# A change to a kernel

A Trainium2 kernel in raw Bass. Each change is traced through the code before it is run; then its result is given, and at the end why.

## The inputs

From the reference program:

~~~python
D_MODEL = 1024
BATCH = 1
SEQ = 1024
DEPTH = 2
CHUNK = 64
N_META = 16
N_HEADS_A = 8
HEAD_DIM = 64
D_A = N_HEADS_A * HEAD_DIM
N_IDX_HEADS = 8
IDX_DIM = HEAD_DIM
TOPK_MAX = 256
POOL_WINDOWS = (2, 4, 8, 16)
N_POOL_GROUPS = len(POOL_WINDOWS)
D_B = D_MODEL // 2
POOL_GROUP_DIM = D_B // N_POOL_GROUPS
Q_BLOCK = 128
ROPE_THETA = 10000.0
EPS = 1e-6
NEG_INF = -1e30
IN_WIDTHS = (D_A, HEAD_DIM, HEAD_DIM, D_A, D_B, D_B, N_IDX_HEADS * IDX_DIM, IDX_DIM, N_IDX_HEADS, 2 * D_MODEL)
D_IN = sum(IN_WIDTHS)
DEPTH_2 = 1
GRID_W = 64
NA_HEADS = 8
NA_KH_MAX = 8
NA_KW = 16
NA_WIDTH = NA_HEADS * HEAD_DIM
SWA_Q_HEADS = 8
SWA_KV_HEADS = 2
SWA_WINDOW = 128
SWA_BLOCK = 128
SWA_Q_WIDTH = SWA_Q_HEADS * HEAD_DIM
SWA_KV_WIDTH = SWA_KV_HEADS * HEAD_DIM
ROPE_THETA_2 = 500000.0
ROPE_DIM = HEAD_DIM // 4
D_FF = 4 * D_MODEL
IN_WIDTH = 3 * NA_WIDTH + SWA_Q_WIDTH + 2 * SWA_KV_WIDTH + 2 * D_MODEL
DEEPNORM_ALPHA = (2.0 * DEPTH_2) ** 0.25
LN_EPS = 1e-5
MASK_VALUE = -1e30
def setup_inputs(seed=0):
    out = dict(first_inputs(seed))
    for name, value in second_inputs(seed + 1).items():
        if name != "x":
            out[name + "_2"] = value
    return out
def setup_inputs(seed=0):
    import zlib
    import numpy as np
    out = dict(_drawn_inputs(seed))
    spreads = {}
    factors = {'meta_tokens': 3.588,
     'q_norm_gain': 8.0,
     'k_norm_gain': 8.0,
     'pool_b': 6.192,
     'ln0_b_2': 2.797,
     'b_in_2': 8.0,
     'na_rpb_2': 8.0,
     'swa_sink_2': 8.0,
     'w_branch_na_2': 3.879,
     'w_branch_swa_2': 4.924,
     'w_out_2': 3.046,
     'b_out_2': 3.352,
     'ln1_b_2': 2.782,
     'b_ff1_2': 7.003,
     'b_ff2_2': 3.33,
     'ln2_b_2': 2.794}
    for name, (base, spread) in spreads.items():
        noise = np.random.default_rng([zlib.crc32(name.encode()), seed]).standard_normal(out[name].shape)
        drawn = base * np.exp(spread * noise) if base else spread * noise
        out[name] = jnp.asarray(drawn.astype(out[name].dtype))
    for name, factor in factors.items():
        out[name] = (out[name] * factor).astype(out[name].dtype)
    return out
~~~

## The kernel

This version passes the check below. Parts that the changes do not touch are left out, as marked.

~~~python
from contextlib import ExitStack
import numpy as np
import concourse.bass as bass
from concourse import mybir
F32 = mybir.dt.float32
F32R = mybir.dt.float32r
ALU = mybir.AluOpType
ACT = mybir.ActivationFunctionType
P = 128
D = 1024
KC = D // P
SEQ = 1024
META = 16
T = SEQ + META
TP = 1044
PIECE1 = TP // 3
DEPTH = 2
HEADS, HD = 8, 64
CHUNK, TOPK = 64, 256
NQ = SEQ // P
WINDOWS = (2, 4, 8, 16)
EPS, LN_EPS = 1e-6, 1e-5
# ... lines 23 to 28 left out
BANK = 512
SCALE = HD ** -0.5
IDX_SCALE = (HEADS ** -0.5) * (HD ** -0.5)
Q0, K0, GA0, U0, GB0, QI0, KI0, MG0 = 0, 512, 640, 1152, 1664, 2176, 2688, 2760
# ... lines 33 to 40 left out
SCORE_COLS = _at
class Signals:
# ... lines 43 to 50 left out
    def inc(self, name, *key, by=1):
        s = self.sem(name)
        self.count[name] += by
        assert (name, *key) not in self.seen, (name, key)
        self.seen[(name, *key)] = self.count[name]
        return s, by
    def dma(self, name, *key):
        return self.inc(name, *key, by=16)
    def at(self, name, *key):
        if self.known is not None:
            return self.sem(name), self.known[(name, *key)]
        return self.sem(name), 1
def program(nc, a, known):
    ctx = ExitStack()
    with ctx:
        S = Signals(ctx, nc, known)
        def sb(name, shape, dt=F32, into=ctx):
            return into.enter_context(nc.sbuf_tensor(name, shape, dt))
        ident = sb("ident", [P, P])
# ... lines 70 to 74 left out
        qk_gain = sb("qk_gain", [P, DEPTH, 2])
# ... lines 76 to 95 left out
        tm = sb("tm", [P, 4, TP])
        H = sb("H", [P, 2, KC, TP], F32R)
        X = sb("X", [P, KC, TP])
        QS = sb("QS", [P, KC, TP], F32R)
        KK = sb("KK", [P, 2, TP], F32R)
        V = sb("V", [P, 9, HD])
        SC = sb("SC", [P, SCORE_COLS])
        def over(first, names):
            out, at = [], first
            for name, shape, dt in names:
                at = -(-at // 32) * 32
                out.append(nc.alloc_sbuf_tensor_at(name, shape, dt, offset=at))
                at += 4 * int(np.prod(shape[1:]))
            return out
        x_at, chunk = nc.sbuf_base - 4 * (2 * KC * TP + 2 * TP + 9 * HD + SCORE_COLS), 4 * TP
# ... lines 111 to 116 stand in the diff
        Q2, K2, V2, bias_e, bias_i, colmask, rowmask, swmask, trig2 = over(z_at, [
            ("Q2", [P, 2, SEQ], F32R), ("K2", [P, 2, 2, SEQ], F32R), ("V2", [P, NQ, P], F32),
            ("bias_e", [P, 2, 14, GRID], F32), ("bias_i", [P, 2, 9, GRID], F32), ("colmask", [P, 14, GRID], F32),
# ... lines 120 to 123 left out
        big = [ctx.enter_context(nc.psum_tensor(f"big{i}", [P, 3 * BANK], F32)) for i in range(2)]
        small = [ctx.enter_context(nc.psum_tensor(f"small{i}", [P, BANK], F32)) for i in range(2)]
# ... lines 126 to 130 left out
        sg_d = dram("silu_scratch", [4, P, TP])
# ... lines 132 to 135 left out
        def ps3(s, rows=slice(0, P)):
            return big[s][rows, :].rearrange("p (b n) -> p b n", b=3)[:, :, 0:PIECE1]
        def v3(ap):
            return ap.rearrange("p (b n) -> p b n", b=3)
        def ps2(s, rows=slice(0, P)):
            return big[s][rows, 0:SEQ]
        pieces1 = [(i * BANK, i * PIECE1, PIECE1) for i in range(3)]
        pieces2 = [(i * BANK, i * BANK, BANK) for i in range(2)]
        loads = []
        def wsrc(w, l, col, n, rows):
            return w[l][:, col:col + n].rearrange("(k p) n -> p k n", p=P), n, rows
        for l in range(DEPTH):
# ... lines 148 to 160 stand in the diff
                loads.append((("yb", l, m), *wsrc(a["w_branch_b"], l, m * P, P, 4)))
            for m in range(8):
                loads.append((("ma", l, m), *wsrc(a["w_in"], l, MG0 + m * P, P, 8)))
# ... lines 164 to 244 left out
        score_units = [(c, hh, j) for c in range(4) for hh in range(2) for j in range(1, NQ)]
# ... lines 246 to 259 left out
                out += [(k[0], 1, k[1]) for k in kts if k[1] < P]
            return out
        def square_sums(key, cols):
# ... lines 263 to 268 stand in the diff
        def _(sp):
            consts = [(ident[:], a["c_ident"]), (rot1[:], a["c_rot1"]), (rot2[:], a["c_rot2"]),
                      (headmean[:], a["c_headmean"]), (allmean[:], a["c_allmean"]),
# ... lines 272 to 288 left out
            for i, (dst, src) in enumerate(consts):
                sp.dma_start(dst, src, allow_slow_non_contiguous=True).then_inc(*S.dma("constants", i))
# ... lines 291 to 300 left out
        def _(pe):
            free = {0: None, 1: None}
            turn = [0]
            def claim(key, emptied_by):
                s = psum_of[key] = turn[0] % 2
                turn[0] += 1
                if free[s] is not None:
                    for e in free[s]:
                        pe.wait_ge(*S.at(*e))
                free[s] = emptied_by
                return s
            def project(job, rhs, pieces, emptied_by, parts=None):
                n = nload[job]
                _, _, cols, rows = loads[n]
                s = claim(job, emptied_by)
                pe.wait_ge(*S.at("weight_lo", n))
                w = [wsp[:, n % 2, part, :].rearrange("p (k n) -> p k n", k=KC) for part in range(2)]
                mm = None
                for k in range(rows):
                    if parts is not None:
                        pe.wait_ge(*S.at(*parts(k)))
                    for i, (wp, xp) in enumerate(((0, 0), (0, 1), (1, 0))):
                        for o, t0, width in pieces:
                            mm = pe.matmul(big[s][0:cols, o:o + width], w[wp][:, k, 0:cols],
                                           rhs(xp, k)[:, t0:t0 + width],
                                           start=(k == 0 and i == 0), stop=(k == rows - 1 and i == 2))
                mm.then_inc(*S.inc("projected", job))
            def plain(name, key, lhsT, rhs_list, pieces, emptied_by, waits, rows=P):
                s = claim((name, *key), emptied_by)
                mm = None
# ... lines 331 to 338 left out
            def attention(units):
                def scores(u):
                    if u["i"] >= 1 and u is not units[0]:
                        pe.wait_ge(*S.at("masked", u["i"] - 1))
                    mm = None
                    for part in range(2):
                        for o, w, k in u["k"][part]:
                            mm = pe.matmul(big[0][:, o:o + w], u["q"], k, start=(part == 0), stop=(part == 1))
                    mm.then_inc(*S.inc("logits", u["i"]))
                def transposes(u, prev):
# ... lines 349 to 352 left out
                    for kt, rows, _ in u["kts"]:
                        mm = pe.transpose(big[1][:, kt * P:(kt + 1) * P], Pb[:, u["i"] % 2, kt * P:(kt + 1) * P],
                                          ident[:])
                    mm.then_inc(*S.inc("turned", u["i"]))
                def values(u, index):
# ... lines 358 to 363 left out
                    for i, (kt, rows, v) in enumerate(u["kts"]):
                        mm = pe.matmul(small[u["hh"]][:, 0:HD], PT[0:rows, u["i"] % 2, kt, :], v,
# ... lines 366 to 389 left out
            for j in range(NQ + 1):
# ... lines 391 to 393 left out
                for c in range(KC):
                    mm = pe.transpose(big[s][:, c * P:c * P + rows], tm[0:rows, j % 2, c * P:(c + 1) * P],
                                      ident[0:rows, 0:rows])
                mm.then_inc(*S.inc("x_transposed", j))
            hi_lo = lambda buf: (lambda part, k: buf[:, part, k, :])
            halves = lambda buf: (lambda part, k: buf[:, 4 * part + k, :])
            for l in range(DEPTH):
                plain("mean_square", (l,), allmean[:], square_sums(("rms", l), slice(0, TP)), pieces1,
                      [("variance", "rms", l)], [("square_sum", "rms", l, 6), ("square_sum_odd", "rms", l, 7)])
                def head_norm_and_rotate(key, y, rows, sq):
                    if sq is not None:
                        plain("head_square", key, headmean[0:rows, 0:rows], [sq], pieces1,
# ... lines 406 to 412 stand in the diff
                                (lambda k: ("normed_lo", "rms", l, k)) if c == 0 else None)
# ... lines 414 to 419 stand in the diff
                pe.wait_ge(*S.at("w_copied", l))
                for j in range(1, NQ):
# ... lines 422 to 431 stand in the diff
                        for j in range(1, NQ):
                            n = visible(j)
                            s = claim(("index", l, c, hh, j), [("relued", l, c, hh, j)])
                            for part in range(2):
                                for o in range(0, n, BANK):
                                    w = min(BANK, n - o)
                                    mm = pe.matmul(big[s][:, o:o + w],
# ... lines 439 to 461 stand in the diff
                            (lambda k: ("pool_lo", l, k)) if m == 0 else None)
                for m in range(8):
                    project(("ma", l, m), hi_lo(H), pieces1, [("ma_sigmoid", l, m)])
                pe.wait_ge(*S.at("q_stacked", "q", l, 3))
                pe.wait_ge(*S.at("k_split", "k", l))
                pe.wait_ge(*S.at("v_ready", l))
# ... lines 468 to 483 left out
            def turn_values(what, c):
                s = claim(("v", what, c), [("v_ready", what, c)])
                pe.wait_ge(*S.at("v_biased", what, c))
                for kt in range(NQ):
                    mm = pe.transpose(big[s][:, kt * P:(kt + 1) * P], tm[:, (c + 1) % 2, kt * P:(kt + 1) * P], ident[:])
# ... lines 489 to 533 left out
            for t in range(NQ):
                s = claim(("final", t), [("out_copied", t)])
                pe.wait_ge(*S.at("ln_normed", 2, KC - 1))
                for c in range(KC):
# ... lines 538 to 544 stand in the diff
                if n >= 2:
                    act.wait_ge(*S.at("projected", loads[n - 2][0]))
                act.wait_ge(*S.at(f"weights{n % RAW}", n))
# ... lines 548 to 550 left out
        def act_attention(act, units, per_chunk, chunk_done):
            for k in range(len(units) + 4):
                if k < len(units):
# ... lines 554 to 559 left out
                    act.activation(Pb[:, i % 2, 0:u["n"]], Lb[:, i % 2, 0:u["n"]], ACT.Exp, bias=negmax[:, i % 4:i % 4 + 1],
                                   scale=SCALE, accum_out=rowsum[:, i % 4:i % 4 + 1]).then_inc(*S.inc("exped", i))
# ... lines 562 to 581 left out
        def _(act):
            weight_hi(act, 0)
            weight_hi(act, 1)
            def after(job):
                weight_hi(act, nload[job] + 2)
# ... lines 587 to 593 stand in the diff
                    act.activation(pool_bs[:, l, i:i + 1], pool_b[:, l, i:i + 1], ACT.Copy,
                                   scale=pool_s[:, l, i:i + 1]).then_inc(*S.inc("pool_bias", l, i))
            act.activation(sink[:, 1, :], sink[:, 0, :], ACT.Copy, scale=1.0 / SCALE).then_inc(*S.inc("sink8"))
            for j in range(NQ + 1):
                act.wait_ge(*S.at("x_transposed", j))
                t0, rows = (0, META) if j == 0 else (META + (j - 1) * P, P)
                act.activation(X[:, :, t0:t0 + rows],
                               big[j % 2][:, 0:KC * P].rearrange("p (k n) -> p k n", k=KC)[:, :, 0:rows],
                               ACT.Copy).then_inc(*S.inc("x_turned", j))
            def split_hi(name, key, dst, src, waits):
                for w in waits:
                    act.wait_ge(*S.at(*w))
                act.activation(dst, src, ACT.Copy).then_inc(*S.inc(name, *key))
            def square(key, c, x, cols, waits):
# ... lines 608 to 612 left out
                act.activation(dst, x, ACT.Square).then_inc(*S.inc("squared", *key, c))
            for l in range(DEPTH):
                for c in range(KC):
                    if l == 0:
                        waits = [("x_turned", NQ), ("x_padded",)]
                    else:
                        act.wait_ge(*S.at("residual", l - 1, c))
                        after(("out", l - 1, c))
                        waits = [("mix_lo", l - 1, 4 + c)] if 2 <= c < 4 else []
                    square(("rms", l), c, X[:, c, :], slice(0, TP), waits)
# ... lines 623 to 629 stand in the diff
                        part = slice(hh * HD, (hh + 1) * HD)
                        act.activation(dst[part, k + hh, :], src[part], ACT.Copy)\
                            .then_inc(*S.inc("q_hi", name, *key, hh))
                def split_k(name, key, src, dst_lo, dst_hi):
                    act.wait_ge(*S.at("roped", name, *key))
                    for half, dst in enumerate((dst_lo, dst_hi)):
                        act.activation(dst, src, ACT.Copy).then_inc(*S.inc("k_hi", name, *key, half))
                for c in range(5):
                    if c < 4:
                        s, x, y = psum_of[("q", l, c)], sc4[2 * (c % 2)], sc4[2 * (c % 2) + 1]
                        act.wait_ge(*S.at("projected", ("q", l, c)))
                        if c >= 2:
                            act.wait_ge(*S.at("q_stacked", "q", l, c - 2))
                        act.activation(v3(x), ps3(s), ACT.Square).then_inc(*S.inc("head_squared", "q", l, c))
                        act.activation(v3(y), ps3(s), ACT.Copy, scale=qk_gain[:, l, 0:1])\
                            .then_inc(*S.inc("raw_copied", "q", l, c))
# ... lines 646 to 649 left out
                s, lo64 = psum_of[("ki", l)], slice(0, HD)
                act.wait_ge(*S.at("projected", ("ki", l)))
                act.activation(v3(tm[lo64, 3, :]), ps3(s, lo64), ACT.Copy).then_inc(*S.inc("raw_copied", "ki", l))
# ... lines 653 to 723 stand in the diff
                    act.activation(v3(tm[:, m % 2, :]), ps3(psum_of[("mb", l, m)]), ACT.Sigmoid)\
                        .then_inc(*S.inc("mb_sigmoid", l, m))
                    after(("mb", l, m))
                    act.wait_ge(*S.at("projected", ("yb", l, m)))
# ... lines 728 to 732 left out
                for m in range(8):
                    act.wait_ge(*S.at("projected", ("ma", l, m)))
# ... lines 735 to 738 left out
                    act.dma_start(ga_d[m], tm[:, m % 2, :]).then_inc(*S.dma(f"ma_out{m % 2}", l, m))
# ... lines 740 to 748 left out
            def ln(i, c0, waits):
# ... lines 750 to 860 left out
        def _(pool):
            def lo_part(ins, name, *key):
                ins.then_inc(*S.inc(name, *key))
            def subtract(name, key, dst, src, hi, waits):
                for w in waits:
                    pool.wait_ge(*S.at(*w))
                pool.tensor_tensor(dst, src, hi.bitcast(F32), ALU.subtract).then_inc(*S.inc(name, *key))
            def weight_lo(n):
                if n < len(loads):
                    _, _, cols, rows = loads[n]
# ... lines 871 to 873 left out
            def after(job):
                weight_lo(nload[job] + 2)
# ... lines 876 to 896 left out
            def times_cos(key, dst, src, trig, waits):
                for w in waits:
                    pool.wait_ge(*S.at(*w))
                pool.tensor_tensor(dst, src, trig, ALU.mult).then_inc(*S.inc("times_cos", *key))
            def add_square(key, cols, c):
# ... lines 902 to 904 left out
                pool.tensor_tensor(total, total, tm[:, 1, cols], ALU.add).then_inc(*S.inc("square_sum_odd", *key, c))
            lo64 = slice(0, HD)
            for l in range(DEPTH):
                for c in range(3, KC if l == 0 else 0, 2):
                    add_square(("rms", l), slice(0, TP), c)
                for c in range(KC):
                    subtract("normed_lo", ("rms", l, c), H[:, 1, c, :], tm[:, 1 + c % 2, :], H[:, 0, c, :],
                             [("normed_hi", "rms", l, c)])
                x_read = [("normed", "rms", l, KC - 1), ("x_saved", l - 1, 7) if l else ("x_stored",)]
# ... lines 914 to 920 stand in the diff
                    if c >= 1:
                        x, y = sc4[2 * ((c - 1) % 2)], sc4[2 * ((c - 1) % 2) + 1]
                        times_cos(("q", l, c - 1), x, y, trig1[:, 0, :],
                                  [("raw_copied", "q", l, c - 1), ("head_square", "q", l, c - 1)])
# ... lines 925 to 942 stand in the diff
                        pool.tensor_copy(dst[:, 0:d], src[:, 0:d]).then_inc(*S.inc("window_edge", l, g, d))
                        pool.tensor_tensor(dst[:, d:TP], src[:, d:TP], src[:, 0:TP - d], ALU.add)\
# ... lines 945 to 947 left out
                        src, d, slot = dst, 2 * d, 3 - slot
                    pool.tensor_tensor(src[:, 0:16], src[:, 0:16], edge[:, g, :], ALU.mult)\
                        .then_inc(*S.inc("window_count", l, g))
                    pool.wait_ge(*S.at("window_count", l, g))
                    pool.tensor_scalar(src, src, 1.0 / w, None, ALU.mult).then_inc(*S.inc("window_mean", l, g))
# ... lines 953 to 964 stand in the diff
                    after(("yb", l, m))
                    pool.wait_ge(*S.at("mb_sigmoid", l, m))
                    pool.wait_ge(*S.at("yb_copied", l, m))
                    y = tm[:, 2 + m % 2, :]
                    pool.tensor_tensor(y, y, tm[:, m % 2, :], ALU.mult).then_inc(*S.inc("yb_gated", l, m))
# ... lines 970 to 1009 left out
            def ln(i, c0):
# ... lines 1011 to 1086 left out
        def _(dve):
            steps = [0]
            def step(ins):
                steps[0] += 1
                ins.then_inc(*S.inc("vector_step", steps[0]))
                dve.wait_ge(*S.at("vector_step", steps[0]))
            def wait(*events):
# ... lines 1094 to 1100 stand in the diff
                wait(("rooted", *key))
                step(dve.reciprocal(out, rt))
                step(dve.tensor_tensor(rt, va, out, ALU.mult))
                step(dve.scalar_tensor_tensor(rt, rt, -0.5, out, ALU.mult, ALU.mult))
                dve.scalar_tensor_tensor(out, rt, 1.5, out, ALU.add, ALU.mult).then_inc(*S.inc("rstd", *key))
                wait(("rstd", *key))
            def rotate(key, x, y, src, sin, last=None):
                wait(("rotated", *key), ("times_cos", *key))
                dve.tensor_tensor(y, src, sin, ALU.mult).then_inc(*S.inc("rot_times_sin", *key))
                wait(("rot_times_sin", *key))
            def stack_q(name, key, src, dst):
                for hh in range(2):
                    own, other = slice(hh * HD, (hh + 1) * HD), slice((1 - hh) * HD, (2 - hh) * HD)
                    wait(("q_hi", name, *key, hh))
                    dve.tensor_tensor(dst(hh, other), src[own], dst(hh, own).bitcast(F32), ALU.subtract)\
                        .then_inc(*(S.inc("q_stacked", name, *key) if hh else S.inc("q_stacking", name, *key)))
            def split_k(name, l, src):
                wait(("k_hi", name, l, 1))
                for half in range(2):
                    dve.tensor_tensor(KK[half * HD:(half + 1) * HD, 1, :], src, KK[0:HD, 0, :].bitcast(F32), ALU.subtract)\
                        .then_inc(*(S.inc("k_split", name, l) if half else S.inc("k_splitting", name, l)))
            def attention(units, mask_waits, gate):
                for k in range(len(units) + 3):
                    if k < len(units):
# ... lines 1125 to 1129 left out
                        dve.tensor_tensor_reduce(out=Lb[:, i % 2, 0:u["n"]], in0=big[0][:, 0:u["n"]], in1=u["mask"],
                                                 scale=1.0, scalar=start, op0=ALU.add, op1=ALU.max,
# ... lines 1132 to 1139 left out
                    if 2 <= k <= len(units) + 1:
                        u, i = units[k - 2], units[k - 2]["i"]
                        s, slot = rowsum[:, i % 4:i % 4 + 1], (k - 2) // 2 % 2
# ... lines 1143 to 1149 left out
                        dve.tensor_scalar(Ob[:, slot, u["hh"] * HD:(u["hh"] + 1) * HD],
                                          small[u["hh"]][:, 0:HD],
                                          rowinv[:, i % 4:i % 4 + 1], None, ALU.mult).then_inc(*S.inc("normed_out", i))
            def add_square(key, cols, c):
                total = square_sums(key, cols)[0]
                wait(("squared", *key, c), ("square_sum", *key, c - 2) if c > 2 else ("squared", *key, 0))
                dve.tensor_tensor(total, total, tm[:, 0, cols], ALU.add).then_inc(*S.inc("square_sum", *key, c))
            def sum_x(i, c, x, event):
                if c >= 1:
                    total = square_sums(("ln", i), slice(0, SEQ))[0]
                    wait(event(c), ("x_sum", i, c - 1) if c > 1 else event(0))
                    dve.tensor_tensor(total, total if c > 1 else x(0), x(c), ALU.add).then_inc(*S.inc("x_sum", i, c))
            X0 = lambda c: X[:, c, META:META + SEQ]
            X2 = lambda c: X[:, c, 0:SEQ]
            dve.memset(X[:, :, T:TP], 0.0).then_inc(*S.inc("x_padded"))
            lo64 = slice(0, HD)
            for l in range(DEPTH):
# ... lines 1167 to 1169 left out
                rstd(("rms", l), ("mean_square", l), ps3(psum_of[("mean_square", l)]), EPS)
                for c in range(KC):
                    if c >= 2:
# ... lines 1173 to 1179 stand in the diff
                    rstd(("head", "q", l, c), ("head_square", "q", l, c), ps3(psum_of[("head_square", "q", l, c)]), EPS)
                    rotate(("q", l, c), x, v3(y), ps3(psum_of[("rotated", "q", l, c)]), v3(trig1[:, 1, :]))
                    step(dve.tensor_tensor(x, x, y, ALU.add))
                    dve.tensor_tensor(x, x, tm[:, 2, :], ALU.mult).then_inc(*S.inc("roped", "q", l, c))
                    stack_q("q", (l, c), x, lambda hh, rows: QS[rows, 2 * c + hh, :])
                rotate(("ki", l), None, v3(tm[lo64, 3, :]), ps3(psum_of[("rotated", "ki", l)], lo64), v3(trig1[lo64, 1, :]))
# ... lines 1186 to 1192 stand in the diff
                    dve.tensor_tensor(tm[:, 2, :], tm[:, 2, :], tm[:, 3, :], ALU.add)\
                        .then_inc(*S.inc("roped", "qi", l, c))
                    stack_q("qi", (l, c), tm[:, 2, :], lambda hh, rows: QIPB[rows, 2 * (c % 2) + hh, :])
                    for hh in range(2):
                        for j in range(1, NQ):
# ... lines 1198 to 1201 left out
                            if h == 0:
                                ins = dve.tensor_scalar(sc, r, w, None, ALU.mult)
                            else:
                                wait(("score_added", l, *score_units[nrelu - (NQ - 1)]))
# ... lines 1206 to 1211 stand in the diff
                    dve.memset(hidden[j], NEG).then_inc(*S.inc("hidden_keys", l, j))
                rounds = [(r, j) for r in range(TOPK // 8) for j in range(1, NQ)]
                for x in range(len(rounds) + 1):
# ... lines 1215 to 1218 left out
                            .then_inc(*S.inc("eight", l, r, j))
                    if x >= 1:
                        r, j = rounds[x - 1]
# ... lines 1222 to 1236 stand in the diff
                    dve.tensor_scalar(sc, sc, TAKEN / 2, NEG, ALU.is_gt, ALU.mult).then_inc(*S.inc("mask_made", l, j))
                for j in range(1, NQ):
                    wait(("mask_made", l, j))
                    dve.memset(hidden[j], NEG).then_inc(*S.inc("mask_ready", l, j))
                def gate(u, bank):
                    c, slot = u["c"], tm[:, 2 + u["c"] % 2, :]
                    if u["q0"] == 0:
                        wait((f"silu_in{c % 2}", l, c), ("attn_lo", l, c - 2) if c >= 2 else ("ma_out1", l, 7))
                        dve.memset(slot[:, T:TP], 0.0).then_inc(*S.inc("attn_padded", l, c))
                    wait(("out_turned", u["i"]))
                    cols = slice(u["q0"], u["q0"] + u["nq"])
# ... lines 1248 to 1250 left out
                for m in range(8):
                    t = tm[:, m % 2, :]
                    wait(("projected", ("ya", l, m)), (f"mix_in{m % 2}", "b", l, m))
# ... lines 1254 to 1256 left out
                    dve.tensor_tensor(t, t, tm[:, 2 + m % 2, :], ALU.add).then_inc(*S.inc("mixed", l, m))
# ... lines 1258 to 1265 left out
            def ln(i, c0):
                cols = slice(c0, c0 + SEQ)
# ... lines 1268 to 1408 left out
~~~

## The check

Each version is built for the chip and then run in the instruction-level simulator with its race detector on. The run must end, and the outputs must be finite and agree with the reference within bounds. A version can fail by a data race, a semaphore race, a deadlock, NaN or inf, wrong values, a read of memory that it has not written, or a refusal by the build. The simulator fills memory that was never written with NaN and refuses most reads of bytes that still belong to an earlier tile.

## Change 1, to the kernel above

~~~diff
--- before.py
+++ after.py
@@ -111,6 +111,7 @@
         z_at = x_at + KC * chunk
         QIPB, = over(x_at, [("QIPB", [P, KC, TP], F32R)])
         trig1, pw = over(x_at + 5 * chunk, [("trig1", [P, 2, TP], F32), ("pw", [P, 4, P], F32)])
+        k_roped, = over(x_at + 4 * chunk, [("k_roped", [P, TP], F32)])
         Lb, Pb, PT, Ob, mask0 = over(x_at, [("Lb", [P, 2, 1040], F32), ("Pb", [P, 2, 9 * P], F32),
                                             ("PT", [P, 2, 9, P], F32), ("Ob", [P, 2, P], F32),
                                             ("mask0", [P, visible(0)], F32)])
@@ -148,13 +149,14 @@
             for c in range(4):
                 loads.append((("q", l, c), *wsrc(a["w_in"], l, Q0 + c * P, P, 8)))
             loads.append((("ki", l), *wsrc(a["w_in"], l, KI0, 72, 8)))
+            loads.append((("kv", l), *wsrc(a["w_in"], l, K0, P, 8)))
             for c in range(4):
                 loads.append((("qi", l, c), *wsrc(a["w_in"], l, QI0 + c * P, P, 8)))
-            loads.append((("kv", l), *wsrc(a["w_in"], l, K0, P, 8)))
+            loads.append((("gatea", l, 0), *wsrc(a["w_in"], l, GA0, P, 8)))
             for g in range(4):
                 loads.append((("u", l, g), *wsrc(a["w_in"], l, U0 + g * P, P, 8)))
                 loads.append((("gateb", l, g), *wsrc(a["w_in"], l, GB0 + g * P, P, 8)))
-            for c in range(4):
+            for c in range(1, 4):
                 loads.append((("gatea", l, c), *wsrc(a["w_in"], l, GA0 + c * P, P, 8)))
             for m in range(8):
                 loads.append((("mb", l, m), *wsrc(a["w_in"], l, MG0 + D + m * P, P, 8)))
@@ -263,6 +265,7 @@
             if key == ("ln", 2):
                 return [tm[:, 2, cols], tm[:, 3, cols]]
             return [norm_sums[:, i, cols] for i in range(2)]
+        sc4 = [SC[:, i * TP:(i + 1) * TP] for i in range(4)]
         psum_of = {}
         block = ctx.enter_context(nc.Block())
         @block.sync
@@ -406,7 +409,6 @@
                               [("variance", "head", *key)], [("head_squared", *key)], rows)
                     plain("rotated", key, rot1[0:rows, 0:rows], [y], pieces1, [("rot_times_sin", *key)],
                           [("raw_copied", *key)], rows)
-                sc4 = [SC[:, i * TP:(i + 1) * TP] for i in range(4)]
                 for c in range(5):
                     if c < 4:
                         project(("q", l, c), hi_lo(H), pieces1, [("raw_copied", "q", l, c)],
@@ -414,6 +416,7 @@
                     if c >= 1:
                         head_norm_and_rotate(("q", l, c - 1), sc4[2 * ((c - 1) % 2) + 1], P, sc4[2 * ((c - 1) % 2)])
                 project(("ki", l), hi_lo(H), pieces1, [("w_copied", l)])
+                project(("kv", l), hi_lo(H), pieces1, [("v_copied", l)])
                 plain("rotated", ("ki", l), rot1[0:HD, 0:HD], [tm[0:HD, 3, :]], pieces1,
                       [("rot_times_sin", "ki", l)], [("raw_copied", "ki", l)], HD)
                 s = claim(("w", l), [("w_ready", l)])
@@ -422,10 +425,22 @@
                     mm = pe.transpose(big[s][:, j * 8:(j + 1) * 8], tm[HD:HD + 8, 3, META + j * P:META + (j + 1) * P],
                                       ident[HD:HD + 8, HD:HD + 8])
                 mm.then_inc(*S.inc("w_turned", l))
+                project(("qi", l, 0), hi_lo(H), pieces1, [("raw_copied", "qi", l, 0)])
+                head_norm_and_rotate(("k", l), sc4[1][0:HD], HD, sc4[0][0:HD])
+                s = claim(("v", l), [("v_ready", l)])
+                pe.wait_ge(*S.at("v_copied", l))
+                for kt in range(9):
+                    rows = min(P, T - kt * P)
+                    mm = pe.transpose(big[s][0:rows, kt * HD:(kt + 1) * HD], sc4[1][HD:P, kt * P:kt * P + rows],
+                                      ident[HD:P, HD:P])
+                mm.then_inc(*S.inc("v_turned", l))
                 for c in range(4):
-                    project(("qi", l, c), hi_lo(H), pieces1, [("raw_copied", "qi", l, c)])
                     plain("rotated", ("qi", l, c), rot1[:], [tm[:, 3, :]], pieces1,
                           [("rot_times_sin", "qi", l, c)], [("raw_copied", "qi", l, c)])
+                    if c < 3:
+                        project(("qi", l, c + 1), hi_lo(H), pieces1, [("raw_copied", "qi", l, c + 1)])
+                    else:
+                        project(("gatea", l, 0), hi_lo(H), pieces1, [("gatea_silu", l, 0)])
                     pe.wait_ge(*S.at("q_stacked", "qi", l, c))
                     pe.wait_ge(*S.at("k_split", "ki", l))
                     for hh in range(2):
@@ -439,23 +454,19 @@
                                                    QIPB[:, 2 * (c % 2) + hh, META + j * P:META + (j + 1) * P],
                                                    KK[:, part, o:o + w], start=(part == 0), stop=(part == 1))
                             mm.then_inc(*S.inc("index_scores", l, c, hh, j))
-                project(("kv", l), hi_lo(H), pieces1, [("v_copied", l)])
-                head_norm_and_rotate(("k", l), tm[0:HD, 3, :], HD, tm[0:HD, 0, :])
-                s = claim(("v", l), [("v_ready", l)])
-                pe.wait_ge(*S.at("v_copied", l))
-                for kt in range(9):
-                    rows = min(P, T - kt * P)
-                    mm = pe.transpose(big[s][0:rows, kt * HD:(kt + 1) * HD], tm[HD:P, 3, kt * P:kt * P + rows],
-                                      ident[HD:P, HD:P])
-                mm.then_inc(*S.inc("v_turned", l))
-                for g in range(4):
-                    project(("u", l, g), hi_lo(H), pieces1, [("u_copied", l, g)])
-                    project(("gateb", l, g), hi_lo(H), pieces1, [("gateb_silu", l, g)])
+                def pool_mix(g):
                     pe.wait_ge(*S.at("pool_weights", l))
                     plain("pool_mixed", (l, g), pw[:, g, :], [tm[:, 0, :]], pieces1, [("pool_scaled", l, g)],
                           [("pooled", l, g)])
-                for c in range(4):
+                for g in range(4):
+                    project(("u", l, g), hi_lo(H), pieces1, [("u_copied", l, g)])
+                    if g:
+                        pool_mix(g - 1)
+                    project(("gateb", l, g), hi_lo(H), pieces1, [("gateb_silu", l, g)])
+                for c in range(1, 4):
                     project(("gatea", l, c), hi_lo(H), pieces1, [("gatea_silu", l, c)])
+                    if c == 1:
+                        pool_mix(3)
                 for m in range(8):
                     project(("mb", l, m), hi_lo(H), pieces1, [("mb_sigmoid", l, m)])
                     project(("yb", l, m), halves(QIPB), pieces1, [("yb_copied", l, m)],
@@ -538,7 +549,11 @@
                     mm = pe.transpose(big[s][:, c * P:(c + 1) * P], X[:, c, t * P:(t + 1) * P], ident[:])
                 mm.then_inc(*S.inc("final_turned", t))
         def chain_temps(key):
-            return (2, 3, 0) if key[0] in ("rms", "ln") else (0, 1, 2) if key[1] == "q" else (1, 2, 0)
+            if key[0] in ("rms", "ln"):
+                return [tm[:, i, :] for i in (2, 3, 0)]
+            if key[1] == "q":
+                return [tm[:, i, :] for i in (0, 1, 2)]
+            return [tm[:, 0, :], tm[:, 1, :], sc4[2]]
         def weight_hi(act, n):
             if n < len(loads):
                 job, _, cols, rows = loads[n]
@@ -587,7 +602,7 @@
             def root(key, rows=slice(0, P), cols=TP):
                 sq, rt, _ = chain_temps(key)
                 act.wait_ge(*S.at("variance", *key))
-                act.activation(tm[rows, rt, 0:cols], tm[rows, sq, 0:cols], ACT.Sqrt).then_inc(*S.inc("rooted", *key))
+                act.activation(rt[rows, 0:cols], sq[rows, 0:cols], ACT.Sqrt).then_inc(*S.inc("rooted", *key))
             act.wait_ge(*S.at("constants_here"))
             for l in range(DEPTH):
                 for i in range(4):
@@ -623,7 +638,6 @@
                 root(("rms", l))
                 for c in range(KC):
                     split_hi("normed_hi", ("rms", l, c), H[:, 0, c, :], tm[:, 1 + c % 2, :], [("normed", "rms", l, c)])
-                sc4 = [SC[:, i * TP:(i + 1) * TP] for i in range(4)]
                 def split_q(name, key, src, dst, k, rows=2):
                     act.wait_ge(*S.at("roped", name, *key))
                     for hh in range(2):
@@ -653,71 +667,86 @@
                 act.activation(v3(tm[HD:HD + 8, 3, :]), ps3(s, slice(HD, HD + 8)), ACT.Copy)\
                     .then_inc(*S.inc("w_copied", l))
                 after(("ki", l))
+                s = psum_of[("kv", l)]
+                act.wait_ge(*S.at("projected", ("kv", l)))
+                act.wait_ge(*S.at("q_stacked", "q", l, 2))
+                act.activation(v3(sc4[0][lo64]), ps3(s, lo64), ACT.Square).then_inc(*S.inc("head_squared", "k", l))
+                act.activation(v3(sc4[1][lo64]), ps3(s, lo64), ACT.Copy, scale=qk_gain[lo64, l, 1:2])\
+                    .then_inc(*S.inc("raw_copied", "k", l))
+                act.activation(v3(sc4[1][HD:P]), ps3(s, slice(HD, P)), ACT.Copy).then_inc(*S.inc("v_copied", l))
+                after(("kv", l))
                 split_k("ki", (l,), tm[lo64, 2, :], KK[0:HD, 0, :], KK[HD:P, 0, :])
                 act.wait_ge(*S.at("w_turned", l))
                 act.activation(widx[:, 1:NQ, :],
                                big[psum_of[("w", l)]][:, 8:NQ * 8].rearrange("p (j h) -> p j h", h=8), ACT.Copy,
                                scale=IDX_SCALE).then_inc(*S.inc("w_ready", l))
-                nrelu = 0
-                for c in range(4):
+                def take_qi(c):
                     act.wait_ge(*S.at("projected", ("qi", l, c)))
                     act.wait_ge(*S.at("q_stacked", "qi", l, c - 1) if c else S.at("k_split", "ki", l))
                     act.activation(v3(tm[:, 3, :]), ps3(psum_of[("qi", l, c)]), ACT.Copy)\
                         .then_inc(*S.inc("raw_copied", "qi", l, c))
                     after(("qi", l, c))
+                def gate_a(c, slot, wait):
+                    act.wait_ge(*S.at("projected", ("gatea", l, c)))
+                    act.wait_ge(*S.at(*wait))
+                    act.activation(v3(tm[:, slot, :]), ps3(psum_of[("gatea", l, c)]), ACT.Silu)\
+                        .then_inc(*S.inc("gatea_silu", l, c))
+                    act.wait_ge(*S.at("gatea_silu", l, c))
+                    act.dma_start(sg_d[c], tm[:, slot, :]).then_inc(*S.dma(f"gate_out{c % 2}", "a", l, c))
+                    after(("gatea", l, c))
+                take_qi(0)
+                root(("head", "k", l), lo64)
+                s = psum_of[("v", l)]
+                act.wait_ge(*S.at("v_turned", l))
+                act.activation(V[:, 0:8, :], big[s][:, 0:8 * HD].rearrange("p (k d) -> p k d", k=8), ACT.Copy)\
+                    .then_inc(*S.inc("v_part", l))
+                act.activation(V[0:META, 8, :], big[s][0:META, 8 * HD:9 * HD], ACT.Copy).then_inc(*S.inc("v_ready", l))
+                nrelu = 0
+                for c in range(4):
                     if c == 0:
                         act.wait_ge(*(S.at("x_saved", l - 1, 7) if l else S.at("x_stored")))
                     split_q("qi", (l, c), tm[:, 2, :], QIPB, 2 * (c % 2))
+                    if c < 3:
+                        take_qi(c + 1)
+                    else:
+                        gate_a(0, 3, ("roped", "qi", l, 3))
                     for hh in range(2):
                         for j in range(1, NQ):
                             n = visible(j)
                             act.wait_ge(*S.at("index_scores", l, c, hh, j))
                             if nrelu >= 2:
                                 act.wait_ge(*S.at("score_added", l, *score_units[nrelu - 2]))
+                            elif nrelu == 0:
+                                act.wait_ge(*S.at("roped", "k", l))
                             act.activation(tm[:, nrelu % 2, 0:n], big[psum_of[("index", l, c, hh, j)]][:, 0:n], ACT.Relu)\
                                 .then_inc(*S.inc("relued", l, c, hh, j))
                             nrelu += 1
-                s = psum_of[("kv", l)]
-                act.wait_ge(*S.at("projected", ("kv", l)))
-                act.wait_ge(*S.at("score_added", l, *score_units[-1]))
-                act.wait_ge(*S.at("q_stacked", "qi", l, 3))
-                act.activation(v3(tm[lo64, 0, :]), ps3(s, lo64), ACT.Square).then_inc(*S.inc("head_squared", "k", l))
-                act.activation(v3(tm[lo64, 3, :]), ps3(s, lo64), ACT.Copy, scale=qk_gain[lo64, l, 1:2])\
-                    .then_inc(*S.inc("raw_copied", "k", l))
-                act.activation(v3(tm[HD:P, 3, :]), ps3(s, slice(HD, P)), ACT.Copy).then_inc(*S.inc("v_copied", l))
-                after(("kv", l))
-                root(("head", "k", l), lo64)
-                split_k("k", (l,), tm[lo64, 1, :], KK[0:HD, 0, :], KK[HD:P, 0, :])
-                s = psum_of[("v", l)]
-                act.wait_ge(*S.at("v_turned", l))
-                act.activation(V[:, 0:8, :], big[s][:, 0:8 * HD].rearrange("p (k d) -> p k d", k=8), ACT.Copy)\
-                    .then_inc(*S.inc("v_part", l))
-                act.activation(V[0:META, 8, :], big[s][0:META, 8 * HD:9 * HD], ACT.Copy).then_inc(*S.inc("v_ready", l))
-                for g in range(4):
-                    act.wait_ge(*S.at("projected", ("u", l, g)))
-                    act.wait_ge(*S.at("k_split", "k", l) if g == 0 else S.at("pool_mixed", l, g - 1))
-                    act.activation(v3(tm[:, 0, :]), ps3(psum_of[("u", l, g)]), ACT.Copy).then_inc(*S.inc("u_copied", l, g))
-                    after(("u", l, g))
-                    act.wait_ge(*S.at("projected", ("gateb", l, g)))
-                    if g:
-                        act.wait_ge(*S.at("pool_gated", l, g - 1))
-                    act.activation(v3(tm[:, 3, :]), ps3(psum_of[("gateb", l, g)]), ACT.Silu)\
-                        .then_inc(*S.inc("gateb_silu", l, g))
-                    after(("gateb", l, g))
+                act.wait_ge(*S.at("index_scores", l, 3, 1, NQ - 1))
+                split_k("k", (l,), k_roped[lo64, :], KK[0:HD, 0, :], KK[HD:P, 0, :])
+                def pool_scale(g):
                     act.wait_ge(*S.at("pool_mixed", l, g))
                     act.wait_ge(*S.at("pool_bias", l, g))
                     act.activation(v3(tm[:, 1, :]), ps3(psum_of[("pool_mixed", l, g)]), ACT.Identity,
                                    scale=pool_s[:, l, g:g + 1], bias=pool_bs[:, l, g:g + 1])\
                         .then_inc(*S.inc("pool_scaled", l, g))
                     split_hi("pool_hi", (l, g), QIPB[:, g, :], tm[:, 1, :], [("pool_gated", l, g)])
-                for c in range(4):
-                    act.wait_ge(*S.at("projected", ("gatea", l, c)))
-                    act.wait_ge(*S.at("pool_lo", l, 3) if c < 2 else S.at(f"gate_out{c % 2}", "a", l, c - 2))
-                    act.activation(v3(tm[:, c % 2, :]), ps3(psum_of[("gatea", l, c)]), ACT.Silu)\
-                        .then_inc(*S.inc("gatea_silu", l, c))
-                    act.wait_ge(*S.at("gatea_silu", l, c))
-                    act.dma_start(sg_d[c], tm[:, c % 2, :]).then_inc(*S.dma(f"gate_out{c % 2}", "a", l, c))
-                    after(("gatea", l, c))
+                for g in range(4):
+                    act.wait_ge(*S.at("projected", ("u", l, g)))
+                    act.wait_ge(*S.at("score_added", l, *score_units[-1]) if g == 0 else S.at("pool_mixed", l, g - 1))
+                    act.activation(v3(tm[:, 0, :]), ps3(psum_of[("u", l, g)]), ACT.Copy).then_inc(*S.inc("u_copied", l, g))
+                    after(("u", l, g))
+                    if g:
+                        pool_scale(g - 1)
+                    act.wait_ge(*S.at("projected", ("gateb", l, g)))
+                    act.wait_ge(*S.at("pool_gated", l, g - 1) if g else S.at("gate_out0", "a", l, 0))
+                    act.activation(v3(tm[:, 3, :]), ps3(psum_of[("gateb", l, g)]), ACT.Silu)\
+                        .then_inc(*S.inc("gateb_silu", l, g))
+                    after(("gateb", l, g))
+                act.wait_ge(*S.at("projected", ("gatea", l, 1)))
+                pool_scale(3)
+                gate_a(1, 1, ("pool_lo", l, 3))
+                gate_a(2, 0, ("pool_mixed", l, 3))
+                gate_a(3, 1, ("gate_out1", "a", l, 1))
                 for m in range(8):
                     act.wait_ge(*S.at("projected", ("mb", l, m)))
                     act.wait_ge(*S.at("yb_gated", l, m - 2) if m >= 2 else S.at(f"gate_out{m}", "a", l, m + 2))
@@ -914,7 +943,6 @@
                 load("pool_weights", (l,), pw[:, :, :], a["pool_w"][l].rearrange("g c d -> c g d"), x_read)
                 load("rotary_tables", (l,), trig1[:, :, :], a["c_trig1"], [])
                 pool.wait_ge(*S.at("rotary_tables", l))
-                sc4 = [SC[:, i * TP:(i + 1) * TP] for i in range(4)]
                 for c in range(5):
                     if c < 4:
                         after(("q", l, c))
@@ -925,18 +953,25 @@
                 after(("ki", l))
                 times_cos(("ki", l), tm[lo64, 2, :], tm[lo64, 3, :], trig1[lo64, 0, :],
                           [("raw_copied", "ki", l), ("q_stacked", "q", l, 3)])
+                after(("kv", l))
+                times_cos(("k", l), sc4[3][lo64], sc4[1][lo64], trig1[lo64, 0, :], [("raw_copied", "k", l)])
+                after(("qi", l, 0))
                 for c in range(4):
-                    after(("qi", l, c))
                     times_cos(("qi", l, c), tm[:, 2, :], tm[:, 3, :], trig1[:, 0, :],
                               [("raw_copied", "qi", l, c)])
-                after(("kv", l))
-                times_cos(("k", l), tm[lo64, 2, :], tm[lo64, 3, :], trig1[lo64, 0, :],
-                          [("rstd", "head", "k", l)])
+                    after(("qi", l, c + 1) if c < 3 else ("gatea", l, 0))
+                def pool_gate(g):
+                    pool.wait_ge(*S.at("pool_scaled", l, g))
+                    pool.wait_ge(*S.at("gateb_silu", l, g))
+                    pool.tensor_tensor(tm[:, 1, :], tm[:, 1, :], tm[:, 3, :], ALU.mult)\
+                        .then_inc(*S.inc("pool_gated", l, g))
+                    subtract("pool_lo", (l, g), QIPB[:, 4 + g, :], tm[:, 1, :], QIPB[:, g, :],
+                             [("pool_hi", l, g), ("k_split", "k", l)])
                 for g, w in enumerate(WINDOWS):
                     after(("u", l, g))
+                    if g:
+                        pool_gate(g - 1)
                     pool.wait_ge(*S.at("u_copied", l, g))
-                    if g:
-                        pool.wait_ge(*S.at("pool_lo", l, g - 1))
                     src, d, slot = tm[:, 0, :], 1, 1
                     while d < w:
                         dst = tm[:, slot, :]
@@ -953,12 +988,8 @@
                     pool.wait_ge(*S.at("window_mean", l, g))
                     pool.tensor_tensor(tm[:, 0, :], src, tm[:, 0, :], ALU.subtract).then_inc(*S.inc("pooled", l, g))
                     after(("gateb", l, g))
-                    pool.wait_ge(*S.at("pool_scaled", l, g))
-                    pool.wait_ge(*S.at("gateb_silu", l, g))
-                    pool.tensor_tensor(tm[:, 1, :], tm[:, 1, :], tm[:, 3, :], ALU.mult)\
-                        .then_inc(*S.inc("pool_gated", l, g))
-                    subtract("pool_lo", (l, g), QIPB[:, 4 + g, :], tm[:, 1, :], QIPB[:, g, :], [("pool_hi", l, g)])
-                for c in range(4):
+                pool_gate(3)
+                for c in range(1, 4):
                     after(("gatea", l, c))
                 for m in range(8):
                     after(("mb", l, m))
@@ -1094,7 +1125,7 @@
                 for e in events:
                     dve.wait_ge(*S.at(*e))
             def rstd(key, name, src, eps, rows=slice(0, P), cols=TP):
-                va, rt, out = (tm[rows, i, 0:cols] for i in chain_temps(key))
+                va, rt, out = (t[rows, 0:cols] for t in chain_temps(key))
                 shaped = (lambda ap: v3(ap)) if cols == TP else (lambda ap: ap)
                 wait(name)
                 dve.tensor_scalar(shaped(va), src, eps, None, ALU.add).then_inc(*S.inc("variance", *key))
@@ -1173,7 +1204,6 @@
                         wait(("normed_lo", "rms", l, c - 2))
                     dve.scalar_tensor_tensor(tm[:, 1 + c % 2, :], X[:, c, :], gain[:, l, c:c + 1], tm[:, 0, :],
                                              ALU.mult, ALU.mult).then_inc(*S.inc("normed", "rms", l, c))
-                sc4 = [SC[:, i * TP:(i + 1) * TP] for i in range(4)]
                 wait(("normed_lo", "rms", l, KC - 1), ("rotary_tables", l))
                 for c in range(4):
                     x, y = sc4[2 * (c % 2)], sc4[2 * (c % 2) + 1]
@@ -1186,7 +1216,12 @@
                 dve.tensor_tensor(tm[lo64, 2, :], tm[lo64, 2, :], tm[lo64, 3, :], ALU.add)\
                     .then_inc(*S.inc("roped", "ki", l))
                 split_k("ki", l, tm[lo64, 2, :])
-                wait(("w_ready", l))
+                rstd(("head", "k", l), ("head_square", "k", l), ps3(psum_of[("head_square", "k", l)], lo64), EPS, lo64)
+                rotate(("k", l), None, v3(sc4[1][lo64]), ps3(psum_of[("rotated", "k", l)], lo64), v3(trig1[lo64, 1, :]))
+                step(dve.tensor_tensor(sc4[3][lo64], sc4[3][lo64], sc4[1][lo64], ALU.add))
+                wait(("x_saved", l - 1, 7) if l else ("x_stored",))
+                dve.tensor_tensor(k_roped[lo64, :], sc4[3][lo64], sc4[2][lo64], ALU.mult).then_inc(*S.inc("roped", "k", l))
+                wait(("w_ready", l), ("v_turned", l), ("roped", "k", l))
                 nrelu = 0
                 for c in range(4):
                     rotate(("qi", l, c), None, v3(tm[:, 3, :]), ps3(psum_of[("rotated", "qi", l, c)]), v3(trig1[:, 1, :]))
@@ -1206,6 +1241,7 @@
                                 ins = dve.scalar_tensor_tensor(sc, r, w, sc, ALU.mult, ALU.add)
                             ins.then_inc(*S.inc("score_added", l, c, hh, j))
                             nrelu += 1
+                split_k("k", l, k_roped[lo64, :])
                 hidden = {j: SC[0:HD, SCORE_AT[j] + visible(j) - CHUNK:SCORE_AT[j] + visible(j)] for j in range(1, NQ)}
                 wait(("score_added", l, *score_units[-1]))
                 for j in range(1, NQ):
@@ -1222,15 +1258,6 @@
                         sc = SC[:, SCORE_AT[j]:SCORE_AT[j] + visible(j)]
                         wait(("eight", l, r, j))
                         dve.match_replace(sc, top8[:, j, :], sc, TAKEN).then_inc(*S.inc("taken", l, r, j))
-                    if x == 3 * (NQ - 1):
-                        rstd(("head", "k", l), ("head_square", "k", l), ps3(psum_of[("head_square", "k", l)], lo64), EPS,
-                             lo64)
-                        rotate(("k", l), None, v3(tm[lo64, 1, :]), ps3(psum_of[("rotated", "k", l)], lo64),
-                               v3(trig1[lo64, 1, :]))
-                        step(dve.tensor_tensor(tm[lo64, 1, :], tm[lo64, 1, :], tm[lo64, 2, :], ALU.add))
-                        dve.tensor_tensor(tm[lo64, 1, :], tm[lo64, 1, :], tm[lo64, 0, :], ALU.mult)\
-                            .then_inc(*S.inc("roped", "k", l))
-                        split_k("k", l, tm[lo64, 1, :])
                 for j in range(1, NQ):
                     sc = SC[:, SCORE_AT[j]:SCORE_AT[j] + visible(j)]
                     wait(("taken", l, TOPK // 8 - 1, j))
~~~

### Trace

1. Hunks in order.
- `k_roped` is added at `x_at + 4*chunk`, one [P, TP] F32 plane over X plane 4.
- `loads`: `kv` moves behind `ki`; `gatea 0` moves behind `qi 3`.
- `sc4` is hoisted.
- PE: `kv` is projected early, and head norm and V transposes run from `sc4[0]`, `sc4[1]`. `qi c+1` is projected before the index scores of c, and `pool_mix(g-1)` comes after `u g`.
- `chain_temps` returns APs; key "k" uses tm0, tm1, `sc4[2]`.
- ACT: new `take_qi`, `gate_a`, `pool_scale`; the k split comes after the scores.
- Pool: times_cos for k goes into `sc4[3]`; `pool_gate(g-1)` comes after `after(("u", l, g))`; the wait on `pool_lo, g-1` is deleted.
- DVE: the k chain precedes the scores, and `split_k("k")` follows them.

2. Space of `k_roped`. The plane is bytes 4*4176 to 5*4176 past x_at. `trig1` holds planes 5 and 6, `pw` the start of plane 7, and the index q's hold QIPB planes 0 to 3. X must be saved first: DVE waits `("x_saved", l - 1, 7) if l else ("x_stored",)`. The next writer of plane 4 is `pool_lo` g=0, held by `("k_split", "k", l)`. No overlap is open.

3. SC planes. Does `kv` overwrite live q data? `sc4[0]`, `sc4[1]` belonged to q 2, and ACT waits `q_stacked, q, l, 2`. `sc4[2]`, `sc4[3]` belonged to q 3. Pool already waited `q_stacked q 3` for ki's times_cos, and DVE's ki rotate waited on that times_cos, so k's reciprocal into `sc4[2]` is ordered. Scores write SC only after `("w_ready", l), ("v_turned", l), ("roped", "k", l)`; of the readers of planes 0 and 1, head_square, rotated and times_cos precede `roped k`, and the V transposes precede `v_turned`. Closed.

4. tm0 and tm1 for k's root against relu. Relu 0 waits `roped k`, and relu 1 follows it on ACT. tm3: `take_qi(0)` comes after `w_turned` and `k_split ki`; `take_qi(c+1)` waits `q_stacked qi c`. `gate_a(0, 3, roped qi 3)` writes tm3 after DVE's last read, and gateb 0 waits `gate_out0, a, l, 0`, so the DMA has read it.

5. PSUM slots, calling ki's A. ki A, kv B, rotated ki A (waits `w_copied`), w B (waits `v_copied`), qi0 A (`rot_times_sin ki`), head_square k B (`w_ready`), rotated k A (`raw_copied qi 0`), v B (`variance head k`), rotated qi0 A (`rot_times_sin k`), qi1 B (`v_ready`), then 14 index claims A to B. Index unit 2 needs `raw_copied qi 1`. ACT issues `take_qi(1)` before its relu loop, needing `projected qi 1`, which PE issues before the index scores, and `q_stacked qi 0`, which DVE reaches after `split_q`. The middle trip c=2 has the same form. In the last trip unit 2 waits `gatea_silu 0`, issued before the relus. No cycle there.

6. Pool phase slots. u0 A, gb0 B, u1 A, pm0 B, gb1 A, u2 B (`pool_scaled 0`), pm1 A (`gateb_silu 1`), gb2 B (`u_copied 2`), u3 A (`pool_scaled 1`), pm2 B, gb3 A, ga1 B (`pool_scaled 2`), pm3 A (`gateb_silu 3`), ga2 B (`gatea_silu 1`), ga3 A (`pool_scaled 3`). ACT copies u g, scales g-1, then takes gateb g, and each awaited event comes earlier in that order. Before `pool_scale(3)` it waits only `projected ga1`, which needs `pool_scaled 2`. Progress holds.

7. Weights. `after` calls on ACT run q, ki, kv, qi0 to 3, gatea0, u and gateb, gatea1 to 3, which is the list order. On Pool `after(("qi", l, 0))` waits for ACT's call in `take_qi(0)`, whose needs (`projected qi 0`, `k_split ki`) use only Pool's earlier work, such as times_cos ki. `qi 1` weights come from `after(kv)`, before PE needs them. Both weight slots are respected.

8. KK reuse. ACT's k split overwrites the index keys after `index_scores, l, 3, 1, NQ-1`, and DVE's half waits `k_hi k 1`. `pool_hi` over QIPB 0 to 3 follows the same ACT wait. `pool_lo` g=1, 2 over `trig1` follows all rotations; `pool_lo` 3 over `pw` follows `pool_mixed 3` through `pool_scaled`.

9. DMA semaphores. gate_out0 receives c=0 and then c=2; ACT waited c=0 at gateb 0. gate_out1 receives c=1 and c=3, the latter waiting on c=1. The two never mix. V is copied before `v_ready`, and `V[0:META, 8]` is unchanged.

10. The deleted wait on Pool. For g=1, Pool's stream is `after(u 1)`; `pool_gate(0)`: wait `pool_scaled 0`, `gateb_silu 0`, multiply tm1; wait `pool_hi 0`, `k_split k`; subtract reading tm1 as `src` (increments `pool_lo 0`); then `pool.wait_ge(*S.at("u_copied", l, g))`; then `tensor_copy` with dst tm1[:, 0:1], and the add writing tm1[:, 1:TP]. Does any wait place `pool_lo 0` complete before that copy? `u_copied 1` is incremented on ACT before `pool_scale(0)` even begins, so it is already met and carries nothing about `pool_lo`. The old code had exactly `pool.wait_ge(*S.at("pool_lo", l, g - 1))` there. `pool_hi` orders ACT's read of tm1, not Pool's own subtract.

11. How serious is step 10? Both instructions are on Pool and touch the same partitions. By the Trainium skill's GPSIMD reference, consecutive Pool instructions are not a barrier between cores, but each core finishes its share of one before starting the next, so on silicon the read of a partition should precede its overwrite. Values would therefore stay right. A detector that accepts only semaphore order sees a read and a write of tm1 that nothing orders, at g=1, 2 and 3 on every schedule. The printed code waits on its own engine's events at such reuses, for instance `roped k` before the scores write over `sc4[2]`. The Trainium skill does not say whether issue order alone satisfies the detector for write-after-read.

12. Operands. k's DVE ops have SBUF inputs on partitions 0 to 63 and PSUM as one input only. V's transposes take `sc4[1][HD:P]` with `ident[HD:P, HD:P]`, both starting at 64. `t[rows, 0:cols]` gives the former shapes. `lo64` is bound in ACT before its use.

13. Weighing. Slots, semaphores, weights and SC reuse close. The one place left without an ordering wait is Pool's `pool_lo g-1` read of tm1 against the next `window_edge` write. It should be harmless in value, and whether it is reported decides the outcome. The forecast leans to a reported data race, with a pass close behind; a deadlock or wrong values look unlikely.

Verdict before the run: it fails with a data race (chance of passing: 42 in 100).

### Result

The version failed with a data race.

~~~text
RaceCondition: Single-core race (core 0)
WRITE(tm) without proper synchronization with prior op READ(tm) which is Pool instruction #73, but this WRITE is only synchronized with Pool instructions through #72.
Prior Instruction I-24788 :  PL TensorTensor wait:S[k_split]>=2 out=[dt.float32r@QIPB_49_set+4176:[[8352, 128], [1, 1044]]] in=[dt.float32@tm_set+1044:[[4176, 128], [1, 1044]], dt.float32@QIPB_49_set:[[8352, 128], [1, 1044]]] op=AluOpType.subtract  update:S[pool_lo]++1
Current Instruction I-24790 :  PL TensorCopy wait:S[u_copied]>=2 out=[dt.float32@tm_set+1044:[[4176, 128], [1, 1]]] in=[dt.float32@tm_set:[[4176, 128], [1, 1]]]  update:S[window_edge]++1
~~~

## Trying a fix

Step 10 found this fault: at g=1 the `TensorCopy` into tm1, waiting `u_copied` >= 2, is synchronized only through Pool #72, while the `pool_lo` subtract reading tm1 is #73. A repair must restore the deleted `pool_lo` wait; directly after `pool_gate(g - 1)` covers every g.

~~~diff
--- before.py
+++ after.py
@@ -972,4 +972,5 @@
                     if g:
                         pool_gate(g - 1)
+                        pool.wait_ge(*S.at("pool_lo", l, g - 1))
                     pool.wait_ge(*S.at("u_copied", l, g))
                     src, d, slot = tm[:, 0, :], 1, 1
~~~

The wait puts the subtract's read of tm1 before the first window write at g=1, 2 and 3; after `pool_gate(3)` the next writer of tm1, `gate_a(1, 1, ...)`, already waits `pool_lo` 3. The awaited increment belongs to an instruction issued just before on Pool and needing nothing later, so no cycle arises. The remaining risk is a fault in later code or the second layer that the early stop hid; the other printed reuses appear ordered, so a pass is likely. Chance of passing: 88 in 100.

The patched version passed the check.

The pass shows that the check meets no other race once this read and the window write are ordered at g=1, 2 and 3, and that the restored wait brings no deadlock; the patched version was not run on a chip. The try says that a repair must restore the deleted wait, which is too strict: a wait on any event ordered after the subtract would order the pair too. The patch cures the fault for the check. It gives up only the back-to-back issue of the subtract and the next window copy on Pool, and the rest of the change stays.

## Why change 1 failed

The rule comes from the message: for the detector, Pool's issue order does not order a write after a read. The wait on `pool_lo` that the change deleted protected these lines before. A chip is probably not harmed: both operands start at the same partition, so the same core serves a given partition in both, and the GPSIMD page of the Trainium skill says a core starts the next instruction once it finishes its share of the last (not run).

On a chip. Only the checker objects to this; by the code and the pages no harm to the result on a chip follows (not run).

The trace in hindsight. The forecast was right, and step 10 decided it: it followed `u_copied` and `pool_hi` and found no wait that covers the subtract.

The result settles the doubt of step 11: issue order on Pool does not satisfy the detector for a write after a read. The patched version passes with one added wait, which bears out in the simulator what steps 3, 5, 6 and 7 conclude on SC reuse, slots and weights. Step 7 rested partly on the left-out lines of `weight_hi` and `weight_lo`. The trace named no second fault, and the run showed none.

To carry over. When a block is moved ahead of code on the same engine that overwrites its buffer, check each wait the diff deletes: to satisfy the detector, the next writer needs a wait on the last reader's completion or on an event ordered after it, or an explicit drain between the two, even on one Pool queue.
